# A change to a kernel

A Trainium2 kernel in raw Bass. Each change is traced through the code before it is run; then its result is given, and at the end why.

## The inputs

From the reference program:

~~~python
D_MODEL = 1024
BATCH = 1
SEQ = 512
DEPTH = 2
DEC_BATCH = 8
DEC_SEQ = 16
PAST_LEN = 512
CHUNK = 64
N_META = 16
N_MIXERS = 2
N_GLA = (DEPTH + 1) // 2
N_CONV = DEPTH // 2
GLA_HEADS = 4
GLA_DK = D_MODEL // 2 // GLA_HEADS
GLA_DV = D_MODEL // GLA_HEADS
GLA_HK = GLA_HEADS * GLA_DK
GLA_HV = GLA_HEADS * GLA_DV
GLA_GATE_RANK = 16
GLA_TAU = 16.0
GLA_IN = 2 * GLA_HK + 2 * GLA_HV + GLA_GATE_RANK
CONV_W = 3
D_FF = 2816
EPS = 1e-6
kernel_name = "hybrid_gla_shortconv_convffn_stream_step"
_drawn_inputs = setup_inputs
def setup_inputs(seed: int = 0) -> dict:
    key = jax.random.key(seed)
    ks = jax.random.split(key, 24)
    def nrm(k, shape, scale):
        return jax.random.normal(k, shape, jnp.float32) * scale
    D, F2 = D_MODEL, 2 * D_FF
    return {
        "x_prompt": nrm(ks[0], (BATCH, SEQ, D), 1.0),
        "x_sample": nrm(ks[1], (DEC_BATCH, DEC_SEQ, D), 1.0),
        "state_gla": nrm(ks[2], (N_GLA, DEC_BATCH, GLA_HEADS, GLA_DK, GLA_DV), 1.0),
        "cache_conv": nrm(ks[3], (N_CONV, DEC_BATCH, CONV_W - 1, D), 1.0),
        "cache_ffn": nrm(ks[4], (DEPTH, DEC_BATCH, CONV_W - 1, F2), 1.0),
        "meta": nrm(ks[5], (N_META, D), 1.0),
        "norm_mix": 1.0 + nrm(ks[6], (DEPTH, D), 0.05),
        "norm_ffn": 1.0 + nrm(ks[7], (DEPTH, D), 0.05),
        "norm_final": 1.0 + nrm(ks[8], (D,), 0.05),
        "gla_w_in": nrm(ks[9], (N_GLA, D, GLA_IN), D ** -0.5),
        "gla_w_gate_up": nrm(ks[10], (N_GLA, GLA_GATE_RANK, GLA_HK), GLA_GATE_RANK ** -0.5),
        "gla_b_gate": nrm(ks[11], (N_GLA, GLA_HK), 0.1),
        "gla_head_gain": 1.0 + nrm(ks[12], (N_GLA, GLA_HEADS, GLA_DV), 0.05),
        "gla_w_out": nrm(ks[13], (N_GLA, GLA_HV, D), GLA_HV ** -0.5),
        "sc_w_in": nrm(ks[14], (N_CONV, D, 3 * D), D ** -0.5),
        "sc_conv_w": nrm(ks[15], (N_CONV, CONV_W, D), CONV_W ** -0.5),
        "sc_w_out": nrm(ks[16], (N_CONV, D, D), D ** -0.5),
        "ffn_w_up": nrm(ks[17], (DEPTH, D, F2), D ** -0.5),
        "ffn_conv_w": nrm(ks[18], (DEPTH, CONV_W, F2), CONV_W ** -0.5),
        "ffn_conv_b": nrm(ks[19], (DEPTH, F2), 0.01),
        "ffn_w_down": nrm(ks[20], (DEPTH, D_FF, D), D_FF ** -0.5),
    }
def setup_inputs(seed=0):
    import zlib
    import numpy as np
    out = dict(_drawn_inputs(seed))
    spreads = {}
    factors = {'ffn_conv_b': 5.579}
    for name, (base, spread) in spreads.items():
        noise = np.random.default_rng([zlib.crc32(name.encode()), seed]).standard_normal(out[name].shape)
        drawn = base * np.exp(spread * noise) if base else spread * noise
        out[name] = __import__('jax').numpy.asarray(drawn.astype(out[name].dtype))
    for name, factor in factors.items():
        out[name] = (out[name] * factor).astype(out[name].dtype)
    return out
~~~

## The kernel

This version passes the check below. Parts that the changes do not touch are left out, as marked.

~~~python
import concourse.bass as bass
from concourse import mybir
F32 = mybir.dt.float32
F32R = mybir.dt.float32r
U8 = mybir.dt.uint8
I32 = mybir.dt.int32
ALU = mybir.AluOpType
ACT = mybir.ActivationFunctionType
AX = mybir.AxisListType
P = 128
D = 1024
KT = D // P
PROMPT = 16 + 512
SEQS, SLEN = 8, 16
SAMPLE = SEQS * SLEN
TOK = PROMPT + SAMPLE
HALF = TOK // 2
HP = PROMPT // 2
HEADS, DV = 4, 256
CH = 128
NCH = PROMPT // CH
TAIL = NCH * CH
FF = 2816
FT = FF // P
ZT = 2 * FT
PADDED = 2 + PROMPT + SEQS * (2 + SLEN)
SB = 2 + PROMPT
SW = 2 + SLEN
YN = PADDED - 2
LAST = PROMPT
ZW = LAST + (1 + SEQS) * SW
BANK = 512
RING = 4
TAU = 16.0
LEVELS = [1, 2, 4, 8, 16, 32, 64]
N_UNITS = 2 * HEADS + 16 + 8 + 2 * (ZT + FT) + 24 + 8
GROUPS = FT // 2
TRIPS = (GROUPS - 3) // 2
RING_TURNS = 3
MIX_G = 4
C_NORM, C_BGATE, C_GAIN = 0, 40, 44
C_SCW, C_FFN = 52, 76
C_CCACHE = C_FFN + 2 * ZT * 4
C_EVEN = C_CCACHE + KT * 16
C_ODD, C_EPS = C_EVEN + 1, C_EVEN + 2
N_PAR = C_EVEN + 3
class SlotPlan:
    def __init__(self):
        self.used = [0] * RING
        self.next = 0
        self.steps = {}
    def straight(self, *names):
        for name in names:
            p = self.next % RING
            self.steps[name] = (p, self.used[p], 0)
            self.used[p] += 1
            self.next += 1
    def loop(self, names, trips):
        per = [0] * RING
        where = [(self.next + j) % RING for j in range(len(names))]
        for p in where:
            per[p] += 1
        seen = [0] * RING
        for name, p in zip(names, where):
            self.steps[name] = (p, self.used[p] + seen[p], per[p])
            seen[p] += 1
        for p in range(RING):
            self.used[p] += trips * per[p]
        self.next += len(names)
    def at(self, name, i=0):
        p, base, per = self.steps[name]
        return p, (base + per * i if per else base)
# ... lines 73 to 92 left out
    for layer in range(2):
# ... lines 94 to 115 left out
def build(nc, x_in, w_in, wgd_in, wgu_in, par_in, reset_in, mask_in, s0_in, zc_in,
          y_out, sp_out, ss_out, zl_out, cl_out):
    slots = plan_slots()
    base = (nc.sbuf_base + 31) // 32 * 32
    at = [base]
    def sb(name, shape, dt=F32, offset=None, size=None):
        if offset is not None:
            return nc.alloc_sbuf_tensor_at(name, shape, dt, offset=offset)
        n = 4
        for d in shape[1:]:
            n *= d
        t = nc.alloc_sbuf_tensor_at(name, shape, dt, offset=at[0])
        at[0] += (n + 31) // 32 * 32
        return t
# ... lines 130 to 138 left out
    par = sb("par", [P, N_PAR])
    rstd = sb("rstd", [P, TOK])
# ... lines 141 to 151 left out
    AT = sb("AT", [P, HEADS, TOK])
    spare = at[0]
    osq = sb("osq", [P, 2, TOK])
    dec = sb("dec", [P, HEADS, 13])
    gla_end = at[0]
    reset = sb("reset", [P, TOK], offset=AT_at)
    gd = sb("gd", [32, TOK], offset=AT_at + T4)
# ... lines 159 to 168 left out
    mask = mask_words[:, :].bitcast(U8).rearrange("p (l t) -> p l t", l=8)
    s0 = sb("s0", [P, 2, SEQS, DV], offset=xh_at)
    snew = sb("snew", [P, 2, SEQS, DV], offset=xh_at + 16384)
    o32 = sb("o32", [P, 2, TOK], offset=xh_at + 32768)
    osum = sb("osum", [P, TOK], offset=xh_at + 32768 + 2 * T4)
    chain = sb("chain", [P, 5, DV], offset=b_at)
    kd = sb("kd", [P, 7, P], offset=b_at + 5120)
    oh = sb("oh", [P, KT, TOK], F32R, offset=sr_at)
    ol = sb("ol", [P, KT, TOK], F32R, offset=qk_at)
    at[0] = qk_at
    gh = sb("gh", [P, 4, TOK], F32R)
    gl = sb("gl", [P, 4, TOK], F32R)
    assert at[0] <= sr_at
    at[0] = sr_at
    y = sb("y", [P, 2, PADDED])
    sg = sb("sg", [P, PADDED])
    hh = sb("hh", [P, TOK])
    cg = sb("cg", [P, TOK])
    bg = sb("bg", [P, 2, TOK])
    assert at[0] <= b_at
    at[0] = b_at
    sq = sb("sq", [P, KT, TOK])
    zc = sb("zc", [P, 2 * ZT, 16])
    zl = sb("zl", [P, 2 * ZT, 18])
    cl = sb("cl", [P, KT, 18])
    zp = sb("zp", [P, 4, ZW])
    at[0] = max(at[0], gla_end)
    assert at[0] <= nc.sbuf_top
    ps = nc.alloc_psum_tensor("ps", [P, RING, 2 * BANK], F32)
    names = ["par_in", "gla_in", "wgd_done", "hi_done", "lo_done", "units_used", "consts",
             "xs_hi", "xs_lo", "sq_done", "sum_done", "std_done", "soft_done", "mask_in", "d_done", "e_done",
             "lev_done", "r_silu", "dec_done", "chain_stored", "osq_done", "osum_done", "o_done", "x_back",
             "zc_in", "pads_in", "y_done", "zl_saved", "gate_silu", "g_done", "cpads_in", "cy_done",
             "cl_saved", "out_done", "written", "tables_out"]
    sem = {n: nc.alloc_semaphore(n) for n in names}
    filled = [nc.alloc_semaphore(f"filled{i}") for i in range(RING)]
    freed = [nc.alloc_semaphore(f"freed{i}") for i in range(RING)]
    landed = [nc.alloc_semaphore(f"landed{i}") for i in range(RING)]
    x_in_s = [nc.alloc_semaphore(f"x_in{i}") for i in range(KT)]
    snew_stored = [nc.alloc_semaphore(f"snew_stored{i}") for i in range(2)]
    s0_in_s = [nc.alloc_semaphore(f"s0_in{i}") for i in range(2)]
    def two(ap):
        return ap.rearrange("p (h t) -> p h t", h=2)
    def slot(p, n=HALF):
        return ps[:, p, :].rearrange("p (h t) -> p h t", h=2)[:, :, 0:n]
    def blocks(ap, n):
        return ap.rearrange("p (n t) -> p n t", t=n)
    def norm_col(n, m):
        return par[:, C_NORM + 8 * n + m:C_NORM + 8 * n + m + 1]
    block = nc.Block()
    block.__enter__()
    @block.sync
    def _(sp):
        sp.dma_start(raw[:, 0, :, :], w_in[0]).then_inc(landed[0], 16)
        sp.dma_start(par[:, :], par_in).then_inc(sem["par_in"], 16)
        for k in range(KT):
            sp.dma_start(x[:, k, :], x_in[:, k, :]).then_inc(x_in_s[k], 16)
            if k % 2 and k // 2 + 1 < RING:
                sp.dma_start(raw[:, k // 2 + 1, :, :], w_in[k // 2 + 1]).then_inc(landed[k // 2 + 1], 16)
        with sp.Fori(0, N_UNITS // RING - 1) as i:
            for j in range(RING):
                sp.wait_ge(sem["lo_done"], RING * i + j + 1)
                sp.dma_start(raw[:, j, :, :], w_in[bass.ds(RING * i + (RING + j), 1)]
                             .rearrange("u p m n -> p (u m) n")).then_inc(landed[j], 16)
    @block.gpsimd
    def _(pool):
        pool.memset(ones[:, :], 1.0)
        pool.memset(ident[:, :], 0.0)
        pool.drain()
        pool.affine_select(out=ident[:, :], in_=ident[:, :], compare_op=ALU.not_equal, fill=1.0, base=0,
                           pattern=[[-1, P]], channel_multiplier=1).then_inc(sem["consts"], 1)
        def low(j, done):
            pool.wait_ge(sem["hi_done"], done)
            pool.tensor_tensor(wl[:, j, :, :], raw[:, j, :, :], wh[:, j, :, :].bitcast(F32),
                               ALU.subtract).then_inc(sem["lo_done"], 1)
        pool.wait_ge(sem["lo_done"], 1)
        for j in range(1, RING):
            low(j, j + 1)
        with pool.Fori(0, N_UNITS // RING - 1) as i:
            for j in range(RING):
                low(j, RING * i + (RING + j + 1))
    @block.tensor
    def _(pe):
        unit = [0]
        def open_slot(step, i=0):
            p, n = slots.at(step, i)
            if not (isinstance(n, int) and n == 0):
                pe.wait_ge(freed[p], n)
            return p
        def copied(step):
            p, n = slots.at(step)
            pe.wait_ge(freed[p], n + 1)
        def weights(n_ready):
            pe.wait_ge(sem["lo_done"], n_ready)
        def project(step, hi, lo, n_ready, ring, cut, i=0, release=1, before=None):
            p = open_slot(step, i)
            weights(n_ready)
# ... lines 266 to 276 left out
            mm.then_inc(filled[p], 1)
        def project_down(step, f0, n_ready, rings, i=0, release=1, g_count=None):
            weights(n_ready)
            pe.wait_ge(sem["g_done"], g_count)
# ... lines 281 to 290 left out
        def norm_sum(n):
            p = open_slot(("norm", n))
            pe.wait_ge(sem["sum_done"], n + 1)
            src = osq[:, 0, :] if n == 0 else hh
            for c, a in ((0, 0), (BANK, HALF)):
                mm = pe.matmul(ps[:, p, c:c + HALF], ones[:, :], src[:, a:a + HALF], start=True, stop=True)
            mm.then_inc(filled[p], 1)
        n_unit = 0
        def x_ready(n):
            return lambda k: pe.wait_ge(sem["xs_lo"], KT * n + k + 1)
        pe.wait_ge(sem["consts"], 1)
        for h in range(HEADS):
# ... lines 303 to 340 left out
        starts = [c * CH for c in range(NCH)] + [TAIL, PROMPT]
        def to_tokens(step, src, release=0):
            p = open_slot(step)
            for t, a in enumerate(starts):
                mm = pe.transpose(ps[:, p, t * P:(t + 1) * P], src[:, a:a + P], ident[:, :])
                if t == 0 and release:
                    mm.then_inc(sem["units_used"], release)
            mm.then_inc(filled[p], 1)
        def value(kind, h, e):
            nonlocal n_unit
            project((kind, h, e), xh, xl, n_unit + 1, n_unit % RING, HALF)
            n_unit += 1
        def transpose_v(h, e):
            copied(("v", h, e))
            to_tokens(("vT", h, e), stage[:, e, :])
# ... lines 356 to 370 left out
        def transpose_k(h):
            pe.wait_ge(sem["lev_done"], 9 * h + 8)
            to_tokens(("kT", h), qk[:, 2 * h, :], release=1 if h == 0 else 0)
        def update(h, j, n, lhsT, rhs):
            p, _ = slots.at(("U", h, j))
            return pe.matmul(ps[:, p, n * DV:(n + 1) * DV], lhsT, rhs, start=True, stop=True,
                             skip_group_check=True), p
# ... lines 378 to 415 left out
                def mm_o(a, z, lhsT, rhs, start, stop):
                    return pe.matmul(ps[:, p, a:z], lhsT, rhs, start=start, stop=stop, skip_group_check=True)
# ... lines 418 to 434 left out
        for m in range(KT):
            project(("w_out", m), oh, ol, n_unit + 1, n_unit % RING, HALF, release=1 if m else 0,
                    before=(lambda k: k % 2 or pe.wait_ge(sem["o_done"], k // 2 + 1)) if m == 0 else None)
            n_unit += 1
        g_before = 0
        for layer in range(2):
            if layer == 1:
# ... lines 442 to 456 left out
                g_before += 2 * MIX_G
            def z_units(g, i=0, release=1, norm=None):
                nonlocal n_unit
                for j in range(4):
                    u = n_unit + j
                    project(("z", layer, g, j), xh, xl, 12 * i + (u + 1), u % RING, HP, i=i,
                            release=release if j == 0 else 1,
                            before=x_ready(norm) if norm is not None and j == 0 else None)
                    if norm is not None and j == 1:
                        norm_sum(norm)
                n_unit += 4
            def down_units(g, count, i=0, release=1):
                nonlocal n_unit
                u = n_unit
                project_down(lambda m: ("down", layer, g, m), 2 * (g % 2), 12 * i + (u + 2),
                             [u % RING, (u + 1) % RING], i=i, release=release, g_count=count)
                n_unit += 2
            z_units(0, release=2 if layer else 1, norm=1 + 2 * layer)
            z_units(1)
            with nc.Fori(0, TRIPS, engines=[mybir.EngineType.PE], hint_back_edge=True) as i:
                for g in range(2):
                    down_units(g, 4 * i + (g_before + 2 * g + 2), i=i)
                    z_units(2 + g, i=i, release=2)
            n_unit += 12 * (TRIPS - 1)
            down_units(8, g_before + 18)
            z_units(10, release=2)
            down_units(9, g_before + 20)
            down_units(10, g_before + 22, release=2)
            g_before += FT
        norm_sum(4)
        assert n_unit == N_UNITS
    @block.vector
    def _(dve):
        def take(step, i=0):
            p, n = slots.at(step, i)
            dve.wait_ge(filled[p], n + 1)
            return p
        def split_low(n, m):
            dve.wait_ge(sem["xs_hi"], KT * min(n, 3) + m + 1)
            dve.scalar_tensor_tensor(out=xl[:, m, :], in0=x[:, m, :], scalar=norm_col(n, m),
                                     in1=xh[:, m, :].bitcast(F32), op0=ALU.mult,
                                     op1=ALU.subtract).then_inc(sem["xs_lo"], 1)
        def sum_squares(n):
            dve.wait_ge(sem["sq_done"], KT * (n + 1))
            src, out = (sq0, osq[:, 0, :]) if n == 0 else (sq, hh[:, :])
            dve.tensor_reduce(out, src[:, :, :].rearrange("p k t -> p t k"), AX.X,
                              ALU.add).then_inc(sem["sum_done"], 1)
        def invert_std(n):
            dve.wait_ge(sem["std_done"], n + 1)
            dve.reciprocal(rstd[:, :], rstd[:, :])
            dve.drain()
        def update_x(steps, n):
            for m in range(KT):
                p = take(steps(m))
                dve.tensor_tensor(two(x[:, m, :]), slot(p), two(x[:, m, :]), ALU.add).then_inc(freed[p], 1)
                if m and n < 4:
                    split_low(n, m - 1)
            if n < 4:
                split_low(n, KT - 1)
            sum_squares(n)
        dve.wait_ge(sem["hi_done"], 1)
        dve.tensor_tensor(wl[:, 0, :, :], raw[:, 0, :, :], wh[:, 0, :, :].bitcast(F32),
                          ALU.subtract).then_inc(sem["lo_done"], 1)
        dve.wait_ge(sem["par_in"], 16)
        for m in range(KT):
            split_low(0, m)
        sum_squares(0)
        dve.wait_ge(sem["gla_in"], 48)
        dve.tensor_copy(wgd[:, :, 0:16], wgd_raw[:, :, :])
        dve.drain()
        dve.tensor_tensor(wgd[:, :, 16:32], wgd_raw[:, :, :], wgd[:, :, 0:16].bitcast(F32),
                          ALU.subtract).then_inc(sem["wgd_done"], 1)
        invert_std(0)
        def take_kq(h):
            p = take(("k", h))
            dve.tensor_tensor(two(qk[:, 2 * h, :]), slot(p), two(rstd[:, :]), ALU.mult).then_inc(freed[p], 1)
            p = take(("q", h))
            dve.scalar_tensor_tensor(out=two(qk[:, 2 * h + 1, :]), in0=slot(p), scalar=float(P) ** -0.5,
                                     in1=two(rstd[:, :]), op0=ALU.mult, op1=ALU.mult).then_inc(freed[p], 1)
        take_kq(0)
        p = take("gate_down")
        dve.tensor_tensor(two(gd[:, :]), slot(p)[0:32], two(rstd[0:32, :]), ALU.mult).then_inc(freed[p], 1)
        for h in range(HEADS):
            p = take(("gate_up", h))
            dve.tensor_scalar(two(pre[:, h, :]), slot(p), par[:, C_BGATE + h:C_BGATE + h + 1], None,
                              ALU.add).then_inc(freed[p], 1)
        take_kq(1)
        dve.wait_ge(sem["soft_done"], 1)
        dve.scalar_tensor_tensor(out=pre[:, :, :], in0=pre[:, :, :], scalar=0.0, in1=soft[:, :, :],
                                 op0=ALU.min, op1=ALU.subtract)
        dve.drain()
        for h in range(HEADS):
            dve.tensor_tensor_scan(b[:, h, :], reset[:, :], pre[:, h, :], 0.0, ALU.mult, ALU.add)
        dve.drain()
        take_kq(2)
        take_kq(3)
        def width(t):
            return TOK if LEVELS[t] < SLEN else TAIL
        def distance(h, t):
            if t < 7:
# ... lines 557 to 559 left out
                dve.tensor_tensor(blocks(dE[:, t % 2, 0:w], 2 * m), bb, ref,
                                  ALU.subtract).then_inc(sem["d_done"], 1)
                return
            for a, z, m in ((0, TAIL, CH), (TAIL, TOK, SLEN)):
                bb = blocks(b[:, h, a:z], m)
                ref = bb[:, :, m - 1:m].to_broadcast([P, (z - a) // m, m])
                last = dve.tensor_tensor(blocks(dE[:, t % 2, a:z], m), ref, bb, ALU.subtract)
            last.then_inc(sem["d_done"], 1)
        def decayed(h, t):
            dve.wait_ge(sem["e_done"], 9 * h + t + 1)
            k, q = qk[:, 2 * h, :], qk[:, 2 * h + 1, :]
            if t < 7:
                m, w = LEVELS[t], width(t)
                for src, part in ((k, slice(0, m)), (q, slice(m, 2 * m))):
                    last = dve.tensor_tensor(blocks(lev[:, t % 2, 0:w], 2 * m)[:, :, part],
                                             blocks(dE[:, t % 2, 0:w], 2 * m)[:, :, part],
                                             blocks(src[:, 0:w], 2 * m)[:, :, part], ALU.mult)
            else:
                src = k if t == 7 else q
                last = dve.tensor_tensor(src, src, dE[:, t % 2, :], ALU.mult)
            last.then_inc(sem["lev_done"], 1)
        def keep(h, lv):
            p = take(("A", h, lv))
            w = TOK if lv == 0 else width(lv - 1)
            dve.copy_predicated(AT[:, h, 0:w], mask[:, lv, 0:w], ps[:, p, 0:w]).then_inc(freed[p], 1)
        def take_value(kind, h, e):
            if kind == "v" and h:
                dve.wait_ge(sem["r_silu"], 2 * (h - 1) + e + 1)
            if kind == "r":
                take(("vT", h, e))
            p = take((kind, h, e))
            dve.tensor_tensor(two(stage[:, e, :]), slot(p), two(rstd[:, :]), ALU.mult).then_inc(freed[p], 1)
        for h in range(HEADS):
            dve.memset(AT[:, h, :], 0.0)
            distance(h, 0)
            distance(h, 1)
            decayed(h, 0)
            if h == 0:
                dve.wait_ge(sem["mask_in"], 16)
            for n, (kind, e) in enumerate((("v", 0), ("v", 1), ("r", 0), ("r", 1))):
                take_value(kind, h, e)
                dve.drain()
                keep(h, 2 * n)
                if n < 3:
                    distance(h, 2 * n + 2)
                decayed(h, 2 * n + 1)
                dve.drain()
                keep(h, 2 * n + 1)
                if n < 3:
                    distance(h, 2 * n + 3)
                decayed(h, 2 * n + 2)
            dve.drain()
        def finish(h):
            p, n = slots.at(("head_norm", h))
            dve.wait_ge(freed[p], n + 1)
            dve.reciprocal(osq[:, 0, :], osq[:, 0, :])
            dve.drain()
            dve.tensor_tensor(o32[:, :, :], o32[:, :, :],
                              osq[:, 0:1, :].to_broadcast([P, 2, TOK]), ALU.mult)
            dve.drain()
            dve.tensor_copy(oh[:, 2 * h:2 * h + 2, :], o32[:, :, :])
            dve.drain()
            dve.tensor_tensor(ol[:, 2 * h:2 * h + 2, :], o32[:, :, :],
                              oh[:, 2 * h:2 * h + 2, :].bitcast(F32), ALU.subtract).then_inc(sem["o_done"], 1)
        for h in range(HEADS):
            dve.wait_ge(sem["dec_done"], h + 1)
            if h:
                dve.wait_ge(sem["chain_stored"], 16 * h)
            p = take(("U", h, 0))
            dve.tensor_copy(chain[:, 0, :], ps[:, p, 0:DV])
            dve.drain()
            for c in range(1, NCH):
                ins = dve.scalar_tensor_tensor(out=chain[:, c, :], in0=chain[:, c - 1, :],
                                               scalar=dec[:, h, c:c + 1], in1=ps[:, p, c * DV:(c + 1) * DV],
                                               op0=ALU.mult, op1=ALU.add)
                if c == NCH - 1:
                    ins.then_inc(freed[p], 1)
                dve.drain()
            dve.wait_ge(s0_in_s[h % 2], 16 * (h // 2 + 1))
            if h >= 2:
                dve.wait_ge(snew_stored[h % 2], 16)
            for s in range(SEQS):
                n = s % 4
                if n == 0:
                    p = take(("U", h, 1 + s // 4))
                ins = dve.scalar_tensor_tensor(out=snew[:, h % 2, s, :], in0=s0[:, h % 2, s, :],
                                               scalar=dec[:, h, 5 + s:6 + s], in1=ps[:, p, n * DV:(n + 1) * DV],
                                               op0=ALU.mult, op1=ALU.add)
                if n == 3:
                    ins.then_inc(freed[p], 1)
            p = take(("U", h, 3))
            dve.scalar_tensor_tensor(out=chain[:, 4, :], in0=chain[:, 3, :], scalar=dec[:, h, 4:5],
                                     in1=ps[:, p, 0:DV], op0=ALU.mult, op1=ALU.add).then_inc(freed[p], 1)
            if h:
                finish(h - 1)
            for e in range(2):
                p = take(("o", h, e))
                dve.wait_ge(sem["osq_done"], 2 * h + e + 1)
                if e == 0:
                    dve.drain()
                dve.scalar_tensor_tensor(out=o32[:, e, :], in0=ps[:, p, 0:TOK],
                                         scalar=par[:, C_GAIN + 2 * h + e:C_GAIN + 2 * h + e + 1],
                                         in1=sr[:, 2 * h + e, :], op0=ALU.mult,
                                         op1=ALU.mult).then_inc(freed[p], 1)
            dve.tensor_tensor(osum[:, :], osq[:, 0, :], osq[:, 1, :], ALU.add).then_inc(sem["osum_done"], 1)
        dve.memset(zp[:, :, 0:2], 0.0)
        finish(HEADS - 1)
        dve.wait_ge(sem["x_back"], 16)
        update_x(lambda m: ("w_out", m), 1)
        def convolve(src, out, w_col, bias):
            dve.tensor_scalar(out, src[:, 0:YN], w_col(0), w_col(3) if bias else None, ALU.mult,
                              ALU.add if bias else ALU.bypass)
            for j in (1, 2):
                dve.drain()
                last = dve.scalar_tensor_tensor(out=out, in0=src[:, j:j + YN], scalar=w_col(j), in1=out,
                                                op0=ALU.mult, op1=ALU.add)
            return last
        def gate_hidden(gate, f):
            up = y[:, 1, :]
            dve.tensor_tensor(hh[:, 0:PROMPT], gate[0][:, 0:PROMPT], up[:, 0:PROMPT], ALU.mult)
            dve.tensor_tensor(blocks(hh[:, PROMPT:TOK], SLEN), gate[1],
                              blocks(up[:, SB:PADDED], SW)[:, :, 0:SLEN], ALU.mult)
            dve.drain()
            dve.tensor_copy(gh[:, f, :], hh[:, :])
            dve.drain()
            dve.tensor_tensor(gl[:, f, :], hh[:, :], gh[:, f, :].bitcast(F32),
                              ALU.subtract).then_inc(sem["g_done"], 1)
        def take_padded(p, zi, factor, cut):
            if cut == HP:
                dve.tensor_tensor(zp[:, zi, 2:SB].rearrange("p (h t) -> p h t", h=2), slot(p, HP),
                                  factor[:, 0:PROMPT].rearrange("p (h t) -> p h t", h=2), ALU.mult)
            else:
                dve.tensor_tensor(zp[:, zi, 2:2 + cut], ps[:, p, 0:cut], factor[:, 0:cut], ALU.mult)
                dve.tensor_tensor(zp[:, zi, 2 + cut:SB], ps[:, p, BANK:BANK + PROMPT - cut],
                                  factor[:, cut:PROMPT], ALU.mult)
            a = BANK + PROMPT - cut
            dve.tensor_tensor(blocks(zp[:, zi, SB:PADDED], SW)[:, :, 2:SW], blocks(ps[:, p, a:a + SAMPLE], SLEN),
                              blocks(factor[:, PROMPT:TOK], SLEN), ALU.mult).then_inc(freed[p], 1)
        def z_unit(step, layer, z, j, i=0):
            zz = z + layer * ZT
            p = take(step, i)
            if not (isinstance(z, int) and zz < 4):
                dve.wait_ge(sem["zl_saved"], zz - 3)
            take_padded(p, j, rstd, HP)
            dve.drain()
            dve.wait_ge(sem["pads_in"], zz + 1)
            def col(c):
                return par[:, bass.ds(zz * 4 + (C_FFN + c), 1)]
            convolve(zp[:, j, :], y[:, j % 2, 0:YN], col, True).then_inc(sem["y_done"], 1)
        def group(layer, g, z0, i=0, f_count=None):
            for j in range(4):
                z_unit(("z", layer, g, j), layer, z0 + j, j, i)
                if j % 2:
                    dve.drain()
                    dve.wait_ge(sem["gate_silu"], f_count + (j + 1) // 2)
                    gate_hidden((sg[:, :], blocks(sg[:, SB:PADDED], SW)[:, :, 0:SLEN]), 2 * (g % 2) + j // 2)
        def down(layer, g, i=0):
            for m in range(KT):
                p = take(("down", layer, g, m), i)
                dve.tensor_tensor(two(x[:, m, :]), slot(p), two(x[:, m, :]), ALU.add).then_inc(freed[p], 1)
            dve.drain()
        def mixer():
            dve.wait_ge(sem["zl_saved"], ZT)
            for g in range(MIX_G + 1):
                if g < MIX_G:
                    for e in range(2):
                        E = 2 * g + e
                        dve.drain()
                        p = take(("mix", g, 3 * e))
                        dve.tensor_tensor(two(bg[:, e, :]), slot(p), two(rstd[:, :]),
                                          ALU.mult).then_inc(freed[p], 1)
                        p = take(("mix", g, 3 * e + 1))
                        dve.tensor_tensor(two(cg[:, :]), slot(p), two(rstd[:, :]), ALU.mult).then_inc(freed[p], 1)
                        dve.drain()
                        dve.tensor_tensor(cg[:, :], cg[:, :], rstd[:, :], ALU.mult)
                        dve.drain()
                        p = take(("mix", g, 3 * e + 2))
                        if E >= 2:
                            dve.wait_ge(sem["cl_saved"], E - 1)
                        take_padded(p, e, cg, HALF)
                        dve.drain()
                        dve.wait_ge(sem["cpads_in"], E + 1)
                        convolve(zp[:, e, :], y[:, 1, 0:YN],
                                 lambda c: par[:, C_SCW + 3 * E + c:C_SCW + 3 * E + c + 1],
                                 False).then_inc(sem["cy_done"], 1)
                        dve.drain()
                        gate_hidden((bg[:, e, :], blocks(bg[:, e, PROMPT:TOK], SLEN)), E % 4)
                if 1 <= g < MIX_G:
                    for m in range(KT):
                        p = take(("mix_out", g - 1, m))
                        dve.tensor_tensor(two(x[:, m, :]), slot(p), two(x[:, m, :]), ALU.add).then_inc(freed[p], 1)
                    dve.drain()
            update_x(lambda m: ("mix_out", MIX_G - 1, m), 3)
        for layer in range(2):
            n = 1 + 2 * layer
            if layer == 1:
                mixer()
                dve.wait_ge(sem["cl_saved"], KT)
            f0 = layer * FT
            invert_std(n)
            group(layer, 0, 0, f_count=f0)
            group(layer, 1, 4, f_count=f0 + 2)
            with dve.Fori(0, TRIPS) as i:
                for g in range(2):
                    down(layer, g, i)
                    group(layer, 2 + g, 8 * i + (8 + 4 * g), i, 4 * i + (f0 + 4 + 2 * g))
            down(layer, 8)
            group(layer, 10, 40, f_count=f0 + 20)
            down(layer, 9)
            update_x(lambda m: ("down", layer, 10, m), n + 1)
            if layer == 0:
                invert_std(2)
        invert_std(4)
        for m in range(KT):
            dve.scalar_tensor_tensor(out=x[:, m, :], in0=x[:, m, :], scalar=norm_col(4, m), in1=rstd[:, :],
                                     op0=ALU.mult, op1=ALU.mult).then_inc(sem["out_done"], 1)
    @block.scalar
    def _(act):
        eps = par[:, C_EPS:C_EPS + 1]
        def take(step, i=0):
            p, n = slots.at(step, i)
            act.wait_ge(filled[p], n + 1)
            return p
        def copied(step):
            p, n = slots.at(step)
            act.wait_ge(freed[p], n + 1)
        def split_high(n, m):
            act.activation(xh[:, m, :], x[:, m, :], ACT.Copy, scale=norm_col(n, m)).then_inc(sem["xs_hi"], 1)
        def square(n, m):
            act.activation((sq0 if n == 0 else sq)[:, m, :], x[:, m, :], ACT.Square).then_inc(sem["sq_done"], 1)
        def root(n):
            p, _ = slots.at(("norm", n))
            take(("norm", n))
            act.activation(two(rstd[:, :]), slot(p), ACT.Sqrt, bias=eps, scale=1.0 / D)
            act.drain()
            act.nop().then_inc(sem["std_done"], 1)
            act.nop().then_inc(freed[p], 1)
        def norm_inputs(steps, n, u=None):
            for m in range(KT):
                copied(steps(m))
                if n < 4:
                    split_high(n, m)
                square(n, m)
                if u is not None:
                    high(u + m)
        def high(u, i=0):
            if isinstance(u, int) and u >= N_UNITS:
                return
            j = u % RING
            act.wait_ge(landed[j], 16 * RING_TURNS * i + 16 * (u // RING + 1))
            if u >= RING:
                act.wait_ge(sem["units_used"], RING * RING_TURNS * i + (u - RING + 1))
            act.activation(wh[:, j, :, :], raw[:, j, :, :], ACT.Copy).then_inc(sem["hi_done"], 1)
        high(0)
        act.dma_start(wgd_raw[:, :, :], wgd_in).then_inc(sem["gla_in"], 16)
        act.dma_start(wgu[:, :], wgu_in).then_inc(sem["gla_in"], 16)
        act.dma_start(reset[:, :], reset_in).then_inc(sem["gla_in"], 16)
        act.wait_ge(sem["par_in"], 16)
        for m in range(KT):
            act.wait_ge(x_in_s[m], 16)
            split_high(0, m)
            if m < 6 and m % 2:
                high(m // 2 + 1)
        for m in range(KT):
            square(0, m)
        act.drain()
        act.wait_ge(sem["xs_lo"], KT)
        act.dma_start(mask_words[:, :], mask_in).then_inc(sem["mask_in"], 16)
        root(0)
        high(4)
        high(5)
        for h in range(HEADS):
            copied(("gate_up", h))
            act.activation(soft[:, h, :], pre[:, h, :], ACT.Abs)
        act.drain()
        act.activation(soft[:, :, :], soft[:, :, :], ACT.Exp, scale=-1.0)
        act.drain()
        act.activation(soft[:, :, :], soft[:, :, :], ACT.Ln, bias=1.0).then_inc(sem["soft_done"], 1)
        for u in range(6, 2 * HEADS + RING):
            high(u)
        def decay(h, t):
            w = TOK if t >= 7 or LEVELS[t] < SLEN else TAIL
            e = dE[:, t % 2, 0:w]
            if t < 8:
                act.wait_ge(sem["d_done"], 8 * h + t + 1)
            if t < 7:
                act.activation(e, e, ACT.Abs)
                act.drain()
                act.activation(e, e, ACT.Exp, scale=-1.0 / TAU).then_inc(sem["e_done"], 1)
            elif t == 7:
                act.activation(e, e, ACT.Exp, scale=1.0 / TAU).then_inc(sem["e_done"], 1)
            else:
                act.wait_ge(sem["lev_done"], 9 * h + 7)
                act.activation(e, b[:, h, :], ACT.Exp, scale=1.0 / TAU).then_inc(sem["e_done"], 1)
        def v_to_tokens(h, e):
            p = take(("vT", h, e))
            c = (2 * h + e) * P
            act.copy(v_tok[:, :, c:c + P], blocks(ps[:, p, 0:6 * P], P)).then_inc(freed[p], 1)
        def gate_r(h, e):
            copied(("r", h, e))
            act.activation(sr[:, 2 * h + e, :], stage[:, e, :], ACT.Silu).then_inc(sem["r_silu"], 1)
        for h in range(HEADS):
# ... lines 862 to 869 left out
            decay(h, 4)
            decay(h, 5)
            v_to_tokens(h, 1)
            gate_r(h, 0)
            high(u + 2)
            decay(h, 6)
            decay(h, 7)
            gate_r(h, 1)
            if h + 1 < HEADS:
                high(u + 3)
            decay(h, 8)
            act.activation(dec[:, h, 0:4], blocks(b[:, h, 0:TAIL], CH)[:, :, CH - 1], ACT.Exp, scale=1.0 / TAU)
            act.activation(dec[:, h, 4:13], blocks(b[:, h, TAIL:TOK], SLEN)[:, :, SLEN - 1], ACT.Exp,
                           scale=1.0 / TAU).then_inc(sem["dec_done"], 1)
        def load_states(h):
            act.dma_start(s0[:, h % 2, :, :], s0_in[:, h, :, :]).then_inc(s0_in_s[h % 2], 16)
        def k_to_tokens(h):
            p = take(("kT", h))
            act.copy(kd[:, 0:5, :], blocks(ps[:, p, 0:5 * P], P))
            for odd in range(2):
                last = act.activation(kd[:, 5 + odd, :], ps[:, p, 5 * P:6 * P], ACT.Copy,
                                      scale=par[:, C_EVEN + odd:C_EVEN + odd + 1])
            last.then_inc(freed[p], 1)
        def head_root(h):
            p = take(("head_norm", h))
            act.activation(two(osq[:, 0, :]), slot(p), ACT.Sqrt, bias=eps, scale=1.0 / DV).then_inc(freed[p], 1)
        take(("r", HEADS - 1, 1))
        load_states(0)
        load_states(1)
        act.wait_ge(sem["lev_done"], 9 * HEADS)
        copied(("A", HEADS - 1, 7))
        act.drain()
        act.dma_start(x[:, :, :], x_in).then_inc(sem["x_back"], 16)
        high(2 * HEADS + 16 + RING - 1)
        k_to_tokens(0)
        for h in range(HEADS):
            if h:
                head_root(h - 1)
            if h + 1 < HEADS:
                k_to_tokens(h + 1)
            copied(("U", h, 3))
            act.dma_start(sp_out[:, h, :], chain[:, 4, :]).then_inc(sem["chain_stored"], 16)
            act.dma_start(ss_out[:, h, :, :], snew[:, h % 2, :, :]).then_inc(snew_stored[h % 2], 16)
            for e in range(2):
                p = take(("o", h, e))
                if e == 0 and h:
                    act.wait_ge(sem["o_done"], h)
                act.activation(osq[:, e, :], ps[:, p, 0:TOK], ACT.Square).then_inc(sem["osq_done"], 1)
            if h + 2 < HEADS:
                load_states(h + 2)
# ... lines 920 to 925 left out
        unit = 2 * HEADS + 16 + RING
        norm_inputs(lambda m: ("w_out", m), 1, unit)
        unit += KT
        def pads(z, j, layer):
            zz = z + layer * ZT
            act.copy(blocks(zp[:, j, SB:PADDED], SW)[:, :, 0:2],
                     zc[:, bass.ds(zz, 1), :].rearrange("p z (s w) -> p (z s) w", w=2)
                     ).then_inc(sem["pads_in"], 1)
        def z_unit(z, j, layer, more=True):
            zz = z + layer * ZT
            act.wait_ge(sem["y_done"], zz + 1)
            act.copy(zl[:, bass.ds(zz, 1), :].rearrange("p z (s w) -> p (z s) w", w=2),
                     blocks(zp[:, j, LAST:ZW], SW)[:, :, 0:2]).then_inc(sem["zl_saved"], 1)
        def gate(f_count):
            act.wait_ge(sem["g_done"], f_count[1])
            act.activation(sg[:, 0:YN], y[:, 0, 0:YN], ACT.Silu).then_inc(sem["gate_silu"], 1)
        act.wait_ge(sem["zc_in"], 16)
        g_before = 0
        for layer in range(2):
            if layer == 1:
# ... lines 946 to 956 left out
                for g in range(MIX_G):
                    for e in range(2):
                        E = 2 * g + e
# ... lines 960 to 963 left out
                        act.copy(cl[:, E, :].rearrange("p (s w) -> p s w", w=2),
                                 blocks(zp[:, E % 2, LAST:ZW], SW)[:, :, 0:2]).then_inc(sem["cl_saved"], 1)
                        if E + 2 < KT:
                            c = C_CCACHE + 16 * (E + 2)
# ... lines 968 to 983 left out
            for j in range(4):
                pads(j, j, layer)
            def z_group(z0, f, more, i=0):
                nonlocal unit
                for j in range(4):
                    z_unit(z0 + j, j, layer)
                    if j % 2 == 0:
                        gate((None, f + j // 2))
                    if more:
                        pads(z0 + j + 4, j, layer)
                    high(unit, i)
                    unit += 1
            def down_units(i=0):
                nonlocal unit
                high(unit, i)
                high(unit + 1, i)
                unit += 2
# ... lines 1001 to 1027 left out
    def _(sp):
        for m in range(KT):
            sp.wait_ge(sem["out_done"], m + 1)
            sp.dma_start(y_out[:, m, :], x[:, m, :]).then_inc(sem["written"], 16)
        sp.wait_ge(sem["written"], 16 * KT)
    block.__exit__(None, None, None)
def _units(w, cols):
    return [w[:, c:c + P].reshape(KT, P, P).transpose(1, 0, 2) for c in cols]
def _down_units(w, f):
    return [w[P * t:P * (t + 1), :].reshape(P, KT, P) for t in f]
def _weights(gla_w_in, gla_w_out, sc_w_in, sc_w_out, up, down):
    import numpy as np
    units = []
# ... lines 1041 to 1045 left out
    def ffn(layer):
        def z(g):
            return _units(up[layer], [P * f + FF * half for f in (2 * g, 2 * g + 1) for half in range(2)])
        def d(g):
            return _down_units(down[layer], (2 * g, 2 * g + 1))
        out = z(0) + z(1)
        for g in range(2, GROUPS):
            out += d(g - 2) + z(g)
        return out + d(GROUPS - 2) + d(GROUPS - 1)
    def mix_z(g):
        return _units(sc_w_in, [P * e + D * part for e in (2 * g, 2 * g + 1) for part in range(3)])
# ... lines 1057 to 1062 left out
def _tiles(a):
    return a.T.reshape(-1, P, a.shape[0]).transpose(1, 0, 2)
def _masks():
    import numpy as np
    out = np.zeros((P, 8, TOK), np.uint8)
    for start, n in [(c * CH, CH) for c in range(NCH)] + [(TAIL, 16), (PROMPT, SAMPLE)]:
        s, t = np.arange(n)[:, None], np.arange(n)[None, :]
        out[:n, 0, start:start + n] = s == t
        for lv, m in enumerate(LEVELS):
            if m < SLEN or n == CH and start < TAIL:
                out[:n, lv + 1, start:start + n] = (s // (2 * m) == t // (2 * m)) & (s % (2 * m) < m) & (t % (2 * m) >= m)
    return out.reshape(P, -1).view(np.int32)
def kernel(**inputs):
# ... lines 1076 to 1081 left out
    par = np.zeros((P, N_PAR), np.float32)
# ... lines 1083 to 1110 left out
    for name, v in ins.items():
        arrays[name] = np.ascontiguousarray(v)
        args.append(nc.dram_tensor(name, v.shape, mb.dt.from_np(v.dtype), kind="ExternalInput").ap())
    for name, shape in outs.items():
        args.append(nc.dram_tensor(name, shape, mb.dt.float32, kind="ExternalOutput").ap())
# ... lines 1116 to 1127 left out
~~~

## The check

Each version is built for the chip and then run in the instruction-level simulator with its race detector on. The run must end, and the outputs must be finite and agree with the reference within bounds. A version can fail by a data race, a semaphore race, a deadlock, NaN or inf, wrong values, a read of memory that it has not written, or a refusal by the build. The simulator fills memory that was never written with NaN and refuses most reads of bytes that still belong to an earlier tile. The race detector takes semaphore waits and drains, with what follows from them, as order. Queue order serves between TensorE's matmuls and transposes, except in the row-tile case below; on another engine it does not order a compute instruction's write after an earlier compute instruction's read, whatever the distance. It also counts as data races, when nothing orders them, two engines on one PSUM bank and 32-partition quadrant, reads included; two matmuls from different row tiles of one tiling mode into one bank and quadrant; and two Pool instructions in which different Q7 cores both read or both write the same 16 partitions, the cores being counted from each operand's start partition. A wait on an engine's compute instruction covers its earlier compute instructions. Most reads of SBUF or PSUM bytes last written under another tensor's name are refused, padding included.

## Change 1, to the kernel above

~~~diff
--- before.py
+++ after.py
@@ -196,7 +196,7 @@
     assert at[0] <= nc.sbuf_top
     ps = nc.alloc_psum_tensor("ps", [P, RING, 2 * BANK], F32)
     names = ["par_in", "gla_in", "wgd_done", "hi_done", "lo_done", "units_used", "consts",
-             "xs_hi", "xs_lo", "sq_done", "sum_done", "std_done", "soft_done", "mask_in", "d_done", "e_done",
+             "xs_hi", "xs_lo", "sq_done", "sum_done", "std_done", "head_std_done", "soft_done", "mask_in", "d_done", "e_done",
              "lev_done", "r_silu", "dec_done", "chain_stored", "osq_done", "osum_done", "o_done", "x_back",
              "zc_in", "pads_in", "y_done", "zl_saved", "gate_silu", "g_done", "cpads_in", "cy_done",
              "cl_saved", "out_done", "written", "tables_out"]
@@ -501,10 +501,20 @@
             src, out = (sq0, osq[:, 0, :]) if n == 0 else (sq, hh[:, :])
             dve.tensor_reduce(out, src[:, :, :].rearrange("p k t -> p t k"), AX.X,
                               ALU.add).then_inc(sem["sum_done"], 1)
+        def inverse_root(step, rooted, count, r, v, d):
+            p = take(step)
+            dve.tensor_scalar(two(v), slot(p), 1.0 / d, par[:, C_EPS:C_EPS + 1], ALU.mult, ALU.add)
+            dve.wait_ge(rooted, count)
+            dve.drain()
+            dve.scalar_tensor_tensor(out=v, in0=v, scalar=-0.5, in1=r, op0=ALU.mult,
+                                     op1=ALU.mult).then_inc(freed[p], 1)
+            dve.drain()
+            dve.tensor_tensor(v, v, r, ALU.mult)
+            dve.drain()
+            dve.scalar_tensor_tensor(out=r, in0=v, scalar=1.5, in1=r, op0=ALU.add, op1=ALU.mult)
+            dve.drain()
         def invert_std(n):
-            dve.wait_ge(sem["std_done"], n + 1)
-            dve.reciprocal(rstd[:, :], rstd[:, :])
-            dve.drain()
+            inverse_root(("norm", n), sem["std_done"], n + 1, rstd[:, :], osq[:, 1, :] if n == 0 else cg[:, :], D)
         def update_x(steps, n):
             for m in range(KT):
                 p = take(steps(m))
@@ -610,10 +620,7 @@
                 decayed(h, 2 * n + 2)
             dve.drain()
         def finish(h):
-            p, n = slots.at(("head_norm", h))
-            dve.wait_ge(freed[p], n + 1)
-            dve.reciprocal(osq[:, 0, :], osq[:, 0, :])
-            dve.drain()
+            inverse_root(("head_norm", h), sem["head_std_done"], h + 1, osq[:, 0, :], osq[:, 1, :], DV)
             dve.tensor_tensor(o32[:, :, :], o32[:, :, :],
                               osq[:, 0:1, :].to_broadcast([P, 2, TOK]), ALU.mult)
             dve.drain()
@@ -706,18 +713,25 @@
             def col(c):
                 return par[:, bass.ds(zz * 4 + (C_FFN + c), 1)]
             convolve(zp[:, j, :], y[:, j % 2, 0:YN], col, True).then_inc(sem["y_done"], 1)
-        def group(layer, g, z0, i=0, f_count=None):
+        def group(layer, g, z0, i=0, f_count=None, late=True):
             for j in range(4):
                 z_unit(("z", layer, g, j), layer, z0 + j, j, i)
-                if j % 2:
-                    dve.drain()
-                    dve.wait_ge(sem["gate_silu"], f_count + (j + 1) // 2)
-                    gate_hidden((sg[:, :], blocks(sg[:, SB:PADDED], SW)[:, :, 0:SLEN]), 2 * (g % 2) + j // 2)
-        def down(layer, g, i=0):
+                if j == 1 or j == 3 and not late:
+                    gate_z(g, j, f_count)
+        def gate_z(g, j, f_count):
+            dve.drain()
+            dve.wait_ge(sem["gate_silu"], f_count + (j + 1) // 2)
+            gate_hidden((sg[:, :], blocks(sg[:, SB:PADDED], SW)[:, :, 0:SLEN]), 2 * (g % 2) + j // 2)
+        def down(layer, g, i=0, late=None):
             for m in range(KT):
+                if m == 2 and late:
+                    late()
                 p = take(("down", layer, g, m), i)
                 dve.tensor_tensor(two(x[:, m, :]), slot(p), two(x[:, m, :]), ALU.add).then_inc(freed[p], 1)
             dve.drain()
+        def gate_mix(E):
+            dve.drain()
+            gate_hidden((bg[:, E % 2, :], blocks(bg[:, E % 2, PROMPT:TOK], SLEN)), E % 4)
         def mixer():
             dve.wait_ge(sem["zl_saved"], ZT)
             for g in range(MIX_G + 1):
@@ -742,10 +756,12 @@
                         convolve(zp[:, e, :], y[:, 1, 0:YN],
                                  lambda c: par[:, C_SCW + 3 * E + c:C_SCW + 3 * E + c + 1],
                                  False).then_inc(sem["cy_done"], 1)
-                        dve.drain()
-                        gate_hidden((bg[:, e, :], blocks(bg[:, e, PROMPT:TOK], SLEN)), E % 4)
+                        if e == 0 or g == 0:
+                            gate_mix(E)
                 if 1 <= g < MIX_G:
                     for m in range(KT):
+                        if m == 2:
+                            gate_mix(2 * g + 1)
                         p = take(("mix_out", g - 1, m))
                         dve.tensor_tensor(two(x[:, m, :]), slot(p), two(x[:, m, :]), ALU.add).then_inc(freed[p], 1)
                     dve.drain()
@@ -757,15 +773,16 @@
                 dve.wait_ge(sem["cl_saved"], KT)
             f0 = layer * FT
             invert_std(n)
-            group(layer, 0, 0, f_count=f0)
+            group(layer, 0, 0, f_count=f0, late=False)
             group(layer, 1, 4, f_count=f0 + 2)
             with dve.Fori(0, TRIPS) as i:
                 for g in range(2):
-                    down(layer, g, i)
-                    group(layer, 2 + g, 8 * i + (8 + 4 * g), i, 4 * i + (f0 + 4 + 2 * g))
-            down(layer, 8)
+                    count = 4 * i + (f0 + 2 + 2 * g)
+                    down(layer, g, i, lambda: gate_z(1 + g, 3, count))
+                    group(layer, 2 + g, 8 * i + (8 + 4 * g), i, count + 2)
+            down(layer, 8, late=lambda: gate_z(9, 3, f0 + 18))
             group(layer, 10, 40, f_count=f0 + 20)
-            down(layer, 9)
+            down(layer, 9, late=lambda: gate_z(10, 3, f0 + 20))
             update_x(lambda m: ("down", layer, 10, m), n + 1)
             if layer == 0:
                 invert_std(2)
@@ -788,12 +805,10 @@
         def square(n, m):
             act.activation((sq0 if n == 0 else sq)[:, m, :], x[:, m, :], ACT.Square).then_inc(sem["sq_done"], 1)
         def root(n):
-            p, _ = slots.at(("norm", n))
-            take(("norm", n))
-            act.activation(two(rstd[:, :]), slot(p), ACT.Sqrt, bias=eps, scale=1.0 / D)
+            p = take(("norm", n))
+            act.activation(two(rstd[:, :]), slot(p), ACT.Ln, bias=eps, scale=1.0 / D)
             act.drain()
-            act.nop().then_inc(sem["std_done"], 1)
-            act.nop().then_inc(freed[p], 1)
+            act.activation(rstd[:, :], rstd[:, :], ACT.Exp, scale=-0.5).then_inc(sem["std_done"], 1)
         def norm_inputs(steps, n, u=None):
             for m in range(KT):
                 copied(steps(m))
@@ -892,7 +907,9 @@
             last.then_inc(freed[p], 1)
         def head_root(h):
             p = take(("head_norm", h))
-            act.activation(two(osq[:, 0, :]), slot(p), ACT.Sqrt, bias=eps, scale=1.0 / DV).then_inc(freed[p], 1)
+            act.activation(two(osq[:, 0, :]), slot(p), ACT.Ln, bias=eps, scale=1.0 / DV)
+            act.drain()
+            act.activation(osq[:, 0, :], osq[:, 0, :], ACT.Exp, scale=-0.5).then_inc(sem["head_std_done"], 1)
         take(("r", HEADS - 1, 1))
         load_states(0)
         load_states(1)
~~~

### Trace

1. The hunks, in order.
   - `names` gains `head_std_done`, one semaphore.
   - `inverse_root` is new on DVE. It reads PSUM `slot(p)` and `par` eps, writes scratch `v`, refines `r`, and increments `freed[p]`. `invert_std` calls it with `rstd` and scratch `osq[:, 1, :]` (n = 0) or `cg`.
   - `finish` calls it with `osq[:, 0, :]` and scratch `osq[:, 1, :]`, and loses its `freed` wait.
   - `group`/`gate_z`/`down` move the j = 3 gate to m == 2 of a later `down`. They touch `hh`, `gh`, `gl`, `g_done`, `gate_silu`.
   - `gate_mix` does the same in the mixer for odd E when g ≥ 1.
   - The layer loop passes the counts and the `late` lambdas.
   - `root` uses Ln, drain, Exp, and no longer increments `freed`; `std_done` sits on the Exp.
   - `head_root` uses Ln, drain, Exp, with `head_std_done` on the Exp.

2. New semaphore. `sem` is built from `names`, so `head_std_done` exists. Writers: four `head_root` calls, each +1, all on ACT. The reader `finish(h)` waits for h + 1, giving 1, 2, 3, 4. These meet exactly and one engine produces them.

3. The arithmetic. ACT gives r = exp(-0.5·ln(s/d + eps)). DVE sets v = s/d + eps, then v = -0.5·v·r, then v = v·r, then r = (v + 1.5)·r. That is one Newton step for the inverse root. Each read after write on DVE has a `dve.drain()` between, or the drain after the `rooted` wait. The ACT Ln to Exp pair has `act.drain()`. Values are sound. Positive s keeps Ln finite.

4. Operands. `tensor_scalar` has one PSUM tensor input, an immediate and a [P, 1] fp32 pointer into `par`; the output `two(v)` is [P, 2, 328], as is `slot(p)` at HALF = 328. `par` was waited for by `par_in` ≥ 16. The later instructions read only SBUF. All are legal.

5. Release counts. Previously ACT incremented `freed[p]` once per norm slot; now the DVE `scalar_tensor_tensor` does, once. It follows the `rooted` wait, which rests on the Exp, after ACT's own Ln. So the next PE write to that slot comes after both readers. The totals are unchanged, and this release closes.

6. The two readers of one slot. Question: what orders ACT's PSUM read against DVE's?
   - DVE: `p = take(step)` waits `filled[p] >= n + 1`, then at once `dve.tensor_scalar(two(v), slot(p), ...)`. Only afterwards comes `dve.wait_ge(rooted, count)`.
   - ACT: `p = take(("norm", n))` waits the same `filled[p]`, then `act.activation(two(rstd[:, :]), slot(p), ACT.Ln, ...)`.
   
   For n = 0, PE's `norm_sum(0)` writes columns 0..327 and 512..839 of slot p, which are two banks (2 KiB each) over all four quadrants, and its last matmul raises `filled[p]`. Both engines pass on that same increment. ACT's earlier wait is `xs_lo` ≥ 8, satisfied by DVE's eight `split_low(0, m)`, well before `invert_std(0)`. DVE's other waits there are `sq_done` ≥ 8 (ACT's squares, before `root(0)`) and `gla_in` ≥ 48 (DMAs issued earlier). None covers ACT's Ln, and no ACT wait covers DVE's `tensor_scalar`. The two reads share both banks and all quadrants, unordered.

7. Whether reads count. The Trainium skill's PSUM page says two engines on one bank × quadrant at once collide, reads against reads included, with wrong data for the readers. The check counts exactly that pair as a data race. The old code avoided it: DVE waited `std_done` and read only `rstd`.

8. The same for heads. `finish(h)` takes `head_norm` and reads `slot(p)`, while ACT's `head_root(h)` takes it and runs Ln on the same slot. Again `head_std_done` is waited for after the DVE read. This repeats for h = 0..3 and for norms 1 to 4: nine places in all.

9. Scratch `v`. In `finish`, `osq[:, 1, :]` was last read by the DVE add into `osum`. PE waited for `osum` before head_norm filled, so the take covers the add. ACT writes `osq[:, 1, :]` for head h + 1 only after `o_done` ≥ h + 1. For norms 1 to 4, `cg` is free: oh's matmuls had finished before the `w_out` takes, and mixer reads of `cg` precede the later drains. For n = 0 the address of `sq0` is left out, so overlap there is not judged.

10. Late gates. Layer 0: group 0 gates at counts 1 and 2. Group 1 gates j = 1 in place and waits for `gate_silu` ≥ 3.
   - Trip 0, g = 0: count = 2, late `gate_z(1, 3, 2)` waits for 4 and writes `gh` index 3.
   - Trip 0, g = 1: count = 4, `gate_z(2, 3, 4)` waits for 6, index 1.
   - Trip 1, g = 0: count = 6, group 3, index 3.
   - Trip 3, g = 1: count = 16, group 8; then `gate_z(9, 3, 18)` and `gate_z(10, 3, 20)` match their groups' f_count.
   
   The lambda is called within its own pass, so `g` and `count` are current.

11. Deadlock from deferral? `down_units(0)` waits for `g_done` ≥ 2, which group 0 supplies before `down(0)`. `down_units(1)` waits for 4, supplied at m == 2 of `down(0)`. `down(9)` needs 20, given in `down(8)`; the last, 22, comes in `down(9)`. `y[:, 1]` is next written in the following group, after the gate. The index being written was last read by a `down` already taken in full. This closes.

12. Mixer. `gate_mix(2 * g + 1)` for g = 1, 2, 3 gives E = 3, 5, 7, in `mix_out` g - 1, with `bg[:, 1]` and `y[:, 1]` not yet overwritten. E = 1 stays in place for g = 0. PE's wait for the mix_out step is left out, so it is not judged.

13. Weighing. The late gates and counts hold on the printed lines. The unordered DVE and ACT reads of one slot exist on every schedule, first at norm 0, early in the run and before any value could differ. The forecast is a data race reported at the first norm slot.

Verdict before the run: it fails with a data race (chance of passing: 4 in 100).

### Result

The version failed with a data race.

~~~text
PsumBankConflict: PSUM bank conflict (core 0): Activation READ(ps) and the earlier DVE READ(ps) both use PSUM bank 4, partitions 0-31, and nothing orders them: the earlier instruction is DVE instruction #13 and engine Activation is only synchronized with DVE instructions through #10.
Prior Instruction I-7316 : DVE TensorScalarPtr wait:S[filled2]>=1 out=[dt.float32@osq_64_set+656:[[1312, 128], [1, 656]]] in=[dt.float32@ps_set+2048:[[4096, 128], [512, 2], [1, 328]], 0.0009765625, dt.float32@par_55_set+558:[[559, 128], [1, 1]]] op0=AluOpType.mult reverse0=False op1=AluOpType.add reverse1=False apply_transpose=False is_tensor_scalar_addr=False is_scalar_tensor_tensor=False is_tensor_tensor_scan=False negate_second_output=False 
Current Instruction I-9580 : ACT Activation wait:S[filled2]>=1 out=[dt.float32@rstd_56_set:[[656, 128], [1, 656]]] in=[dt.float32@ps_set+2048:[[4096, 128], [512, 2], [1, 328]], dt.float32@par_55_set+558:[[559, 128], [1, 1]], 0.0009765625, 0] func=ActivationFunctionType.Ln 
~~~

## Trying a fix

Step 6 found this fault: DVE `TensorScalarPtr` (instruction #13) and the ACT `Ln` both wait only `filled2>=1` and read PSUM bank 4, partitions 0-31. The `rooted` wait must precede the DVE read; in the shared `inverse_root` it also mends the heads of step 8.

~~~diff
--- before.py
+++ after.py
@@ -504,6 +504,6 @@
         def inverse_root(step, rooted, count, r, v, d):
             p = take(step)
+            dve.wait_ge(rooted, count)
             dve.tensor_scalar(two(v), slot(p), 1.0 / d, par[:, C_EPS:C_EPS + 1], ALU.mult, ALU.add)
-            dve.wait_ge(rooted, count)
             dve.drain()
             dve.scalar_tensor_tensor(out=v, in0=v, scalar=-0.5, in1=r, op0=ALU.mult,
~~~

The wait on the Exp also covers ACT's earlier Ln, so DVE reads the slot only afterwards; the drain still orders `v`, and counts stay as they were. The main risk is the head slot, now freed by DVE in `finish(h - 1)` after its take of `U` 3 of head h. If left-out PE lines put `head_norm` before those updates, a deadlock follows. The hidden address of `sq0` is a smaller risk. A pass is more likely than not. Chance of passing: 74 in 100.

The patched version passed the check.

The pass confirms in the simulator that the two reads are ordered in all nine places; the patched version was not run on a chip. The patch cures the fault: DVE's read now follows ACT's `Ln` and `Exp`. It gives up the overlap of the `tensor_scalar` with those two activations and keeps the rest of the change. The forecast's deadlock rested on left-out PE lines and did not occur. No other printed place needs mending.

## Why change 1 failed

The deciding rule, in the check's text and the Trainium skill's PSUM page, is that two engines may not be on one bank and quadrant unordered, reads included. The earlier kernel had only ACT read the slot; DVE waited for `std_done` or for `freed[p]` and touched only SBUF.

On a chip. The Trainium skill measured ScalarE-read against VectorE-read on one bank × quadrant as raising `PSUM_COLLISION`, with mostly wrong data for the readers. Both reads here are released by the same increment. Not run on a chip.

The trace in hindsight. Step 6 decided it, with the rule of step 7, and step 8 extended it to the nine places. Those steps hold. Step 5 looked only at the slot's next PE write, not at the two reads before it. Step 9 rested partly on left-out lines: PE's wait for `osum`, and the address of `sq0` against `osq[:, 1, :]`. Step 12 left PE's `mix_out` wait open. The patched version keeps those scratch buffers, the DVE release of the slot and the late gates of steps 10 to 12, so those doubts are settled as far as the check goes.

To carry over. When a change makes a second engine read a PSUM slot that another engine already reads, check that one read is ordered after the other, directly or through other waits, because a shared `filled` wait orders neither and two unordered reads of one bank and quadrant can collide.
